# A change to a kernel

A Trainium2 kernel in raw Bass. Each change is traced through the code before it is run; then its result is given, and at the end why.

## The inputs

From the reference program:

~~~python
D_MODEL = 1024
BATCH = 1
SEQ = 2048
DEPTH = 1
N_MIXERS = 2
NORM_EPS = 1e-6
GLA_HEADS = 4
GLA_DK = D_MODEL // 2
GLA_DV = D_MODEL
GLA_DK_HEAD = GLA_DK // GLA_HEADS
GLA_DV_HEAD = GLA_DV // GLA_HEADS
GLA_RANK = 16
GLA_TAU = 16.0
GLA_CHUNK = 64
GLA_IN = 2 * GLA_DK + GLA_DV + GLA_RANK + GLA_DV
DSW_HEADS = 16
DSW_HEAD_DIM = D_MODEL // DSW_HEADS
DSW_WIDTH = DSW_HEADS * DSW_HEAD_DIM
DSW_GROUPS = ((128, 1), (512, 4), (2048, 16))
N_GROUPS = len(DSW_GROUPS)
DSW_IN = N_GROUPS * 3 * DSW_WIDTH + DSW_WIDTH
REL_BUCKETS = 32
REL_MAX_DIST = 2048
CTX_LEN = 256
GRID_W = 64
D_MIX = D_MODEL
D_ATTN = D_MIX // 2
D_CONV = D_MIX - D_ATTN
HEAD_DIM = 64
N_Q_HEADS = D_ATTN // HEAD_DIM
N_KV_HEADS = 2
GROUP = N_Q_HEADS // N_KV_HEADS
ROPE_AXIS_DIM = HEAD_DIM // 2
ROPE_THETA = 10000.0
Q_BLOCK = 128
CONV_WIDTH = 31
CONV_PAD = (CONV_WIDTH - 1) // 2
EPS = 1e-6
Q_LO, Q_HI = 0, D_ATTN
K_LO, K_HI = Q_HI, Q_HI + N_KV_HEADS * HEAD_DIM
D_IN = ZC_HI
def setup_inputs(seed=0):
    out = dict(first_inputs(seed))
    for name, value in second_inputs(seed + 1).items():
        if name != "x":
            out[name + "_2"] = value
    return out
def setup_inputs(seed=0):
    import zlib
    import numpy as np
    out = dict(_drawn_inputs(seed))
    spreads = {}
    factors = {'ctx_2': 8.0,
     'b_mod_2': 4.063,
     'norm_w_2': 3.521,
     'q_norm_w_2': 8.0,
     'k_norm_w_2': 8.0,
     'conv_b_2': 8.0,
     'conv_ln_w_2': 4.416,
     'conv_ln_b_2': 8.0,
     'b_pw_2': 8.0}
    for name, (base, spread) in spreads.items():
        noise = np.random.default_rng([zlib.crc32(name.encode()), seed]).standard_normal(out[name].shape)
        drawn = base * np.exp(spread * noise) if base else spread * noise
        out[name] = __import__('jax').numpy.asarray(drawn.astype(out[name].dtype))
    for name, factor in factors.items():
        out[name] = (out[name] * factor).astype(out[name].dtype)
    return out
~~~

## The kernel

This version passes the check below. Parts that the changes do not touch are left out, as marked.

~~~python
from contextlib import ExitStack
import numpy as np
import concourse.bass as bass
from concourse import mybir
F32 = mybir.dt.float32
F32R = mybir.dt.float32r
U32 = mybir.dt.uint32
ALU = mybir.AluOpType
ACT = mybir.ActivationFunctionType
AX_X = mybir.AxisListType.X
ds = bass.ds
P = 128
SEQ, D = 2048, 1024
KT = D // P
TB = 512
NB = SEQ // TB
NT = TB // P
EPS = 1e-6
UP = 1
GLA_H, GLA_DK, GLA_DV, RANK, CHUNK = 4, 128, 256, 16, 64
# ... lines 21 to 27 left out
GROUPS, GROUP_GAP = 4, 32
# ... lines 29 to 54 left out
def modulation(nc, d, keep):
    with ExitStack() as ctx:
# ... lines 57 to 86 left out
        with nc.Block() as block:
            @block.sync
            def _(sp):
# ... lines 90 to 100 left out
                for name, src in (("sel", "sel"), ("reset", "reset"), ("w_alpha", "gla_w_alpha")):
                    sp.dma_start(keep[name][:], d[src]).then_inc(keep["consts"], 16)
            @block.scalar
            def _(act):
# ... lines 105 to 124 left out
                for n in range(NS):
                    act.wait_ge(slab_used, UP + n + 1)
                    for g in range(GROUPS if n < NS - 1 else GROUPS // 2):
                        part = slice(GROUP_GAP * g, GROUP_GAP * g + 1)
                        act.activation(rows[part, WC * n:WC * (n + 1)], bank[n % 2][part, :], ACT.Copy).then_inc(row_copied, 1)
# ... lines 130 to 175 left out
            def _(dve):
                dve.memset(vrows[:], 0.0).then_inc(rows_clear, 1)
                dve.wait_ge(cols_made, UP + 1)
                dve.tensor_copy(cols[:], ps_cols[:]).then_inc(cols_copied, 1)
                dve.wait_ge(tanh_made, UP + 1)
                dve.wait_ge(cols_copied, UP + 1)
                dve.scalar_tensor_tensor(csil[:], ctan[:], 1.0, cols[:, 0:24], ALU.add, ALU.mult).then_inc(mod_step, 1)
                dve.wait_ge(mod_step, UP + 1)
                dve.tensor_scalar(csil[:], csil[:], 0.5, None, ALU.mult).then_inc(silu_made, 1)
                dve.tensor_scalar(keep["half_gn"][:], col("gla_norm_g"), 0.5, None, ALU.mult).then_inc(mod_step, 1)
                for c in range(1, KT):
                    dve.wait_ge(x_squared, UP + c + 1)
                    if c > 1:
                        dve.wait_ge(x_added, UP + c - 1)
                    dve.tensor_tensor(total[:], square[:, 0, :] if c == 1 else total[:], square[:, c % 2, :], ALU.add).then_inc(x_added, 1)
                dve.wait_ge(x_summed, UP + 1)
                dve.tensor_scalar(mean[:], ps_sum[:], 1.0 / D, EPS, ALU.mult, ALU.add).then_inc(x_mean, 1)
                dve.wait_ge(x_rs0, UP + 1)
                newton_rsqrt(dve, root[:], mean[:], step_t[:], x_step, 0)
                dve.wait_ge(x_step, UP + 4)
                for c in range(KT):
                    dve.tensor_tensor(xr[:, c, :], xr[:, c, :], root[:], ALU.mult).then_inc(x_normed, 1)
                dve.wait_ge(slab_used, UP + NS)
                for g in range(GROUPS // 2, GROUPS):
                    part = slice(GROUP_GAP * g, GROUP_GAP * g + 1)
                    dve.tensor_copy(rows[part, WC * (NS - 1):WC * NS], bank[(NS - 1) % 2][part, :]).then_inc(last_copied, 1)
                dve.wait_ge(mods_made, UP + 1)
                dve.tensor_tensor(modv[:, 0, :], ps_mod[:], col("ada_b"), ALU.add).then_inc(mod_step, 1)
                dve.wait_ge(mod_step, UP + 3)
                dve.scalar_tensor_tensor(gains[:, 0, :], modv[:, 0, 8:16], 1.0, col("norm_g"), ALU.add, ALU.mult).then_inc(mod_step, 1)
                dve.wait_ge(mod_step, UP + 4)
                def rest_h(c):
                    dve.wait_ge(h_hi, UP + c + 1)
                    dve.scalar_tensor_tensor(a_lo[:, c, :], xr[:, c, :], modv[:, 0, c:c + 1], a_hi[:, c, :].bitcast(F32), ALU.add, ALU.subtract
                                             ).then_inc(h_lo, 1)
                for c in range(KT):
                    dve.wait_ge(x_normed, UP + c + 1)
                    dve.tensor_scalar(xr[:, c, :], xr[:, c, :], gains[:, 0, c:c + 1], None, ALU.mult).then_inc(x_scaled, 1)
                    if c >= 2:
                        rest_h(c - 2)
                rest_h(KT - 2)
                rest_h(KT - 1)
                dve.wait_ge(h_lo, UP + KT)
def newton_rsqrt(dve, y, v, t, step, n):
    dve.tensor_tensor(t, v, y, ALU.mult).then_inc(step, 1)
    dve.wait_ge(step, UP + n + 1)
    dve.scalar_tensor_tensor(t, t, -0.5, y, ALU.mult, ALU.mult).then_inc(step, 1)
    dve.wait_ge(step, UP + n + 2)
    dve.scalar_tensor_tensor(y, t, 1.5, y, ALU.add, ALU.mult).then_inc(step, 2)
SMALL_STEPS = 14
def small_rsqrt(dve, y, v, t, step, n):
    dve.tensor_scalar(t.bitcast(U32), v.bitcast(U32), 1, None, ALU.logical_shift_right).then_inc(step, 1)
    dve.wait_ge(step, UP + n + 1)
    dve.tensor_scalar(y.bitcast(U32), t.bitcast(U32), -1.0, float(0x5f3759df), ALU.mult, ALU.add).then_inc(step, 1)
    for i in range(3):
        dve.wait_ge(step, UP + n + 2 + 4 * i)
        newton_rsqrt(dve, y, v, t, step, n + 2 + 4 * i)
def gla_block(nc, d, keep):
    NPROJ = 24
# ... lines 235 to 240 stand in the diff
        n = len(LATER_AT) * (b - 1) + LATER_AT.index(j)
        return n if n < len(IN2_COLS) else None
    with ExitStack() as ctx:
        sb, ps, sem = pools(nc, ctx, "gla")
        cols, modv, gains, ident = keep["cols"], keep["modv"], keep["gains"], keep["ident"]
        def col(name):
            at, n = VROWS[name]
            return cols[:, at:at + n]
        a_hi, a_lo = keep["a_hi"], keep["a_lo"]
        xr = keep["xr"]
        o_t = keep["x1"]
        xrc = sb("xrc", [P, 2, TB])
        qk = sb("qk", [P, 2, GLA_H, TB])
        v_tok = sb("v_tok", [P, NT, D])
        zb = sb("zb", [P, GLA_H, TB])
        eb = sb("eb", [P, GLA_H, TB])
        tmp = sb("tmp", [P, 6, TB])
        w_raw = keep["w_raw"]
        w_hi, w_lo = keep["w_hi"][0:3], keep["w_lo"][0:3]
        w2_hi, w2_lo = keep["w_hi"][3], keep["w_lo"][3]
        glr_raw, w_alpha, sel, reset, ones = (keep[n] for n in ("glr_raw", "w_alpha", "sel", "reset", "ones"))
        glr_hi = sb("glr_hi", [P, KT, RANK], F32R)
        glr_lo = sb("glr_lo", [P, KT, RANK], F32R)
        glr_t = sb("glr_t", [RANK, TB])
        qe, qb, ke, kd, kdt, att = (sb(n, [P, GLA_H, P]) for n in ("qe", "qb", "ke", "kd", "kdt", "att"))
        dec = sb("dec", [P, GLA_H, 2])
        s_in = sb("s_in", [P, 2, GLA_H, GLA_DV])
        s_mid = sb("s_mid", [P, GLA_H, GLA_DV])
        on = sb("on", [P, D])
        ost = sb("ost", [P, 4, GLA_H])
        G = [ps(f"bank_g{i}", [P, TB]) for i in range(2)]
        T = [ps(f"bank_t{i}", [P, TB]) for i in range(2)]
        A = ps("bank_a", [P, TB])
        KV = ps("bank_kv", [P, TB])
        O = ps("bank_o", [P, 2, TB])
        def kv_at(h, c):
            return ((KV, T[1]), (A, T[0]))[h // 2][c][:, GLA_DV * (h % 2):GLA_DV * (h % 2 + 1)]
        scores_seen = sem("scores_seen")
        consts, glr_split, cleared = keep["consts"], sem("glr_split"), sem("cleared")
        x_sq, x_added, x_summed, x_mean, x_ln, x_rs0, x_step, x_scaled = (
            sem(n) for n in ("x_sq", "x_added", "x_summed", "x_mean", "x_ln", "x_rs0", "x_step", "x_scaled"))
        h_hi, h_lo = keep["h_hi"], keep["h_lo"]
        x_landed = [sem(f"x_landed{i}") for i in range(2)]
        xr_landed = [sem(f"xr_landed{i}") for i in range(2)]
        w_landed = keep["w_landed"]
        pair_landed = [sem(f"pair_landed{s}") for s in range(3)]
        w_kept = [sem(f"w_kept{s}") for s in range(3)]
        w2_rounded, w2_rest, w2_kept = sem("w2_rounded"), sem("w2_rest"), sem("w2_kept")
        w_rounded, w_rest, proj, proj_out = sem("w_rounded"), sem("w_rest"), sem("proj"), sem("proj_out")
        glr_done, glr_copied, z, zc, zstep, la, scan = (
            sem(n) for n in ("glr_done", "glr_copied", "z", "zc", "zstep", "la", "scan"))
        vt, v_copied = sem("vt"), sem("v_copied")
        dif, exps, qs_dve, qs_pool = sem("dif"), sem("exps"), sem("qs_dve"), sem("qs_pool")
        a_done, kd_done, kdt_copied, at_done = sem("a_done"), sem("kd_done"), sem("kdt_copied"), sem("at_done")
        kv, smid, snew, o_done = sem("kv"), sem("smid"), sem("snew"), sem("o_done")
        osq, oms, ors_step, on_done, ot, ot_copied = (
            sem(n) for n in ("osq", "oms", "ors_step", "on_done", "ot", "ot_copied"))
# ... lines 298 to 301 left out
        u_sq, u_added, u_sum, u_ms, u_ln, u_rs0, u_step, u_scaled, u_hi_made, u_lo_made, u_stored = (
            sem(n) for n in ("u_sq", "u_added", "u_sum", "u_ms", "u_ln", "u_rs0", "u_step", "u_scaled", "u_hi_made", "u_lo_made",
                             "u_stored"))
        u_mean, u_root = on[:, 0:TB], on[:, TB:2 * TB]
        u_early, pair_early = keep["u_early"], keep["pair_early"]
        WC = TB
        NS = 3 * D // WC
        csil, group_sum = keep["csil"], keep["group_sum"]
        wslab = (v_tok[:].rearrange("p t n -> p (t n)").rearrange("p (k n) -> p k n", k=KT), o_t)
        mod_row = [on[0:GROUP_ROWS, WC * i:WC * (i + 1)] for i in range(2)]
        mod_bank, mod_at = T[1], O[:, 0, 0:6 * KT].rearrange("p (j v) -> p j v", v=2)
        slab_landed = [sem(f"slab_landed{i}") for i in range(2)]
        rows_clear, slab_used, row_copied, row_turned, mod_step = (
            sem(n) for n in ("rows_clear", "slab_used", "row_copied", "row_turned", "mod_step"))
        w_in = d["gla_w_in"].rearrange("(k p) n -> p k n", p=P)
        w_out = d["gla_w_out"].rearrange("(k p) n -> p k n", p=P)
        x_t = d["x_t"].rearrange("(c p) t -> p c t", p=P)
        h1t = d["h1t"].rearrange("(c p) t -> p c t", p=P)
        u_of = {part: d[part].rearrange("(c p) t -> p c t", p=P) for part in ("u_hi", "u_lo")}
        def tok(t):
            return slice(P * t, P * (t + 1))
        nc.all_engine_barrier()
        with nc.Block() as block:
            @block.sync
            def _(sp):
                def load_raw(n):
                    g, col0 = n // 4, P * (n % 4)
                    src, at = (w_in, g * TB) if g < 4 else (w_in, g * TB + RANK) if g < 6 else (w_out, (g - 6) * TB)
                    if n >= 2:
                        sp.wait_ge(w_rest, UP + n - 1)
                    sp.dma_start(w_raw[n % 2][:], src[:, :, at + col0:at + col0 + P]).then_inc(w_landed[n % 2], 16)
                def keep_split(n):
                    sp.wait_ge(w_rest, UP + n + 1)
                    for part, tile in (("w1_hi", w_hi[n % 3]), ("w1_lo", w_lo[n % 3])):
                        sp.dma_start(d[part][n], tile[:].rearrange("p k n -> p (k n)").bitcast(F32)).then_inc(w_kept[n % 3], 16)
                def load_pair(n):
                    j = n % NW
                    sp.wait_ge(proj, UP + n - 2)
                    if n < NW + 3:
                        sp.wait_ge(w_kept[n % 3], UP + 32 * (n // 3))
                    if n < 2 * NW:
                        sp.wait_ge(w_kept[j % 3], UP + 32 * (j // 3 + 1))
                    for part, tile in (("w1_hi", w_hi[n % 3]), ("w1_lo", w_lo[n % 3])):
                        sp.dma_start(tile[:].rearrange("p k n -> p (k n)").bitcast(F32), d[part][j]).then_inc(pair_landed[n % 3], 16)
                w_in2 = d["w_in_2"].rearrange("(k p) n -> p k n", p=P)
                def load_later(m):
                    if m >= 2:
                        sp.wait_ge(w2_rest, UP + m - 1)
                    else:
                        sp.wait_ge(w_rest, UP + NW - 1 + m)
                    sp.dma_start(w_raw[m % 2][:], w_in2[:, :, IN2_COLS[m]:IN2_COLS[m] + P]).then_inc(w_landed[m % 2], 16)
                def keep_later(m):
                    sp.wait_ge(w2_rest, UP + m + 1)
                    for part, tile in (("w2_hi", w2_hi), ("w2_lo", w2_lo)):
                        sp.dma_start(d[part][m], tile[:].rearrange("p k n -> p (k n)").bitcast(F32)).then_inc(w2_kept, 16)
                def load(n):
                    if n < NW:
# ... lines 359 to 368 stand in the diff
                def load_early_u():
                    for half in range(2):
                        chunks = slice(4 * half, 4 * half + 4)
                        for part, dst in (("u_hi", a_hi), ("u_lo", a_lo)):
                            sp.dma_start(dst[:, chunks, :].bitcast(F32), u_of[part][:, chunks, 0:TB]).then_inc(u_early[half], 16)
                def store_h1(b):
                    sp.wait_ge(h1, UP + b * 8 + 8)
                    sp.dma_start(h1t[:, :, ds(b * TB, TB)], o_t[:]).then_inc(h1_stored, 16)
                for b in range(NB):
                    for j in range(NW):
                        if b == 0:
                            keep_split(j)
                        load(b * NW + j + 2)
                        if b == 0 and j == NW - 1:
                            load_later(0)
                        m = later_tile(b, j)
                        if m is not None and m + 1 < len(IN2_COLS):
                            load_later(m + 1)
                        m = later_tile(b, j - 2)
                        if m is not None:
                            keep_later(m)
                        c = j - 23
                        if 0 <= c < KT:
                            sp.wait_ge(x1, UP + b * 8 + max(c - 1, 0))
                            sp.dma_start(xrc[:, c % 2, :], x_t[:, c, b * TB:(b + 1) * TB]).then_inc(xr_landed[c % 2], 16)
                            if c in (1, 2) and b + 1 < NB:
                                half = slice(4 * (c - 1), 4 * c)
                                sp.wait_ge(y_lo, UP + b * 8 + 4 * c)
# ... lines 397 to 409 stand in the diff
                load_early_pair(0)
                sp.wait_ge(proj, UP + NB * NW)
                load_early_u()
                load_early_pair(1)
            @block.gpsimd
            def _(pool):
                pool.memset(att[:], 0.0).then_inc(cleared, 1)
                pool.memset(s_in[:, 0, :, :], 0.0).then_inc(cleared, 1)
                def later_rest(b, j):
                    m = later_tile(b, j)
                    if m is not None:
                        pool.wait_ge(w2_rounded, UP + m + 1)
                        pool.tensor_tensor(w2_lo[:], w_raw[m % 2][:], w2_hi[:].bitcast(F32), ALU.subtract).then_inc(w2_rest, 1)
                def ahead(n):
                    later_rest(n // NW, n % NW)
                    if n + 1 < NW:
                        pool.wait_ge(w_rounded, UP + n + 2)
                        pool.tensor_tensor(w_lo[(n + 1) % 3][:], w_raw[(n + 1) % 2][:], w_hi[(n + 1) % 3][:].bitcast(F32),
                                           ALU.subtract).then_inc(w_rest, 1)
                def decay_k(b, t):
                    u = b * PER + t
                    pool.wait_ge(exps, UP + u * 5 + 2)
                    pool.wait_ge(a_done, UP + u)
                    pool.tensor_tensor(ke[:], qk[:, 1, :, tok(t)], tmp[:, 1, :].rearrange("p (h i) -> p h i", h=4), ALU.mult).then_inc(qs_pool, 1)
                    pool.wait_ge(exps, UP + u * 5 + 4)
                    pool.wait_ge(kd_done, UP + u)
                    pool.tensor_tensor(kd[:], qk[:, 1, :, tok(t)], tmp[:, 3, :].rearrange("p (h i) -> p h i", h=4), ALU.mult).then_inc(qs_pool, 1)
                ahead(-1)
                for b in range(0, NB):
                    for g in range(0, 3):
                        for s in range(4):
                            ahead(b * NW + g * 4 + s)
                    for s in range(4):
                        ahead(b * NW + 12 + s)
                        if s == 2:
                            decay_k(b, 0)
                    for t in range(PER):
                        ahead(b * NW + 16 + 2 * t)
                        if t + 1 < PER:
                            decay_k(b, t + 1)
                        ahead(b * NW + 17 + 2 * t)
                    for g in range(0, 2):
                        for s in range(4):
                            ahead(b * NW + 24 + g * 4 + s)
            @block.tensor
            def _(pe):
                def gemm(group, s, banks=G, first_wait=None, between=None):
                    m = group * 4 + s
                    hi, lo = w_hi[m % 3], w_lo[m % 3]
                    if m < NW:
                        pe.wait_ge(w_rest, UP + m + 1)
                    else:
                        pe.wait_ge(pair_landed[m % 3], UP + 32 * (m // 3 - (NW - m % 3 + 2) // 3 + 1))
                    for k in range(KT):
                        if k == BETWEEN_AT and between is not None:
                            between()
                        if first_wait is not None:
# ... lines 467 to 608 left out
            def _(act):
# ... lines 610 to 657 left out
                def decays(b, t):
# ... lines 659 to 663 left out
                    for n, (src, scale) in enumerate(((eb[:, :, tok(0)], 1 / 16), (eb[:, :, tok(0)], -1 / 16),
                                                      (zb[:, :, tok(t)], 1 / 16), (eb[:, :, tok(1)], 1 / 16))):
                        act.activation(tmp[:, n, :].rearrange("p (h i) -> p h i", h=4), src, ACT.Exp, scale=scale).then_inc(exps, 1)
# ... lines 667 to 677 left out
                for b in range(0, NB):
# ... lines 679 to 684 left out
                                       scale=float(GLA_DK) ** -0.5 if j < 4 else 1.0).then_inc(proj_out, 1)
                        if b == 0 and 1 <= j < NS - 1:
                            act.wait_ge(slab_used, UP + j)
                            load_slab(j + 1)
                        if b:
                            if j == 0:
                                rsqrt_x1(b - 1)
                            if j in (1, 2):
                                for c in range(4 * (j - 1), 4 * j):
                                    square_h1(b - 1, c)
                            if j == 4:
                                root_of_h(b - 1)
                            if j in (5, 6):
                                for c in range(4 * (j - 5), 4 * (j - 4)):
                                    round_u(b - 1, c)
                    at0 = VROWS["gla_b_alpha"][0]
                    for h, bank in enumerate((O[:, 0, :], O[:, 1, :], A[:], KV[:])):
                        act.wait_ge(z, UP + b * 4 + h + 1)
                        act.activation(zb[:, h, :], bank, ACT.Identity, bias=cols[:, at0 + h:at0 + h + 1]).then_inc(zc, 1)
                    for j in range(8):
                        round_next(b * 8 + 2 + j // 4, j % 4)
                        if j == 6:
                            decays(b, 0)
                        if j >= 2:
                            act.wait_ge(vt, UP + b * 8 + j - 1)
                        act.wait_ge(proj, UP + b * NW + 8 + j + 1)
                        act.activation(tmp[:, 4 + j % 2, :], G[j % 2][:], ACT.Copy).then_inc(proj_out, 1)
                        if j == 0:
                            act.wait_ge(zc, UP + b * 4 + 4)
                            act.wait_ge(h1, UP + b * 8)
                            act.activation(eb[:], zb[:], ACT.Abs).then_inc(zstep, 1)
                        if j == 1:
                            act.wait_ge(zstep, UP + b * 3 + 1)
                            act.activation(eb[:], eb[:], ACT.Exp, scale=-1.0).then_inc(zstep, 1)
                        if j == 2:
                            act.wait_ge(zstep, UP + b * 3 + 2)
                            act.activation(eb[:], eb[:], ACT.Ln, bias=1.0).then_inc(zstep, 1)
                    def copy_kdt(t):
                        act.wait_ge(kd_done, UP + b * PER + t + 1)
                        act.activation(kdt[:].rearrange("p h i -> p (h i)"), KV[:], ACT.Copy).then_inc(kdt_copied, 1)
                    copy_kdt(0)
                    for t in range(PER):
                        u = b * PER + t
                        act.wait_ge(ot, UP + u * 2)
                        for h in range(GLA_H):
                            act.wait_ge(o_done, UP + u * 4 + 2 + h // 2 * 2)
                            act.activation(on[:, GLA_DV * h:GLA_DV * (h + 1)], O[:, h // 2, GLA_DV * (h % 2):GLA_DV * (h % 2 + 1)],
                                           ACT.Square, accum_out=ost[:, 0, h:h + 1]).then_inc(osq, 1)
                        round_next(b * 8 + 4 + t // 2, 2 * (t % 2))
                        act.wait_ge(ors_step, UP + u * SMALL_STEPS + SMALL_STEPS)
                        act.wait_ge(osq, UP + u * 4 + 4)
                        for h in range(GLA_H):
                            act.activation(on[:, GLA_DV * h:GLA_DV * (h + 1)], O[:, h // 2, GLA_DV * (h % 2):GLA_DV * (h % 2 + 1)],
                                           ACT.Copy, scale=ost[:, 2, h:h + 1]).then_inc(on_done, 1)
                        if t + 1 < PER:
                            decays(b, t + 1)
                        for i in range(2):
# ... lines 742 to 748 stand in the diff
                                                   ACT.Copy).then_inc(ot_copied, 1)
                                if t + 1 < PER:
                                    copy_kdt(t + 1)
                            act.wait_ge(proj, UP + b * NW + 16 + r + 1)
                            if r >= 2:
                                act.wait_ge(r_done, UP + b * 8 + r - 1)
                            act.activation(tmp[:, 4 + r % 2, :], G[r % 2][:], ACT.Tanh, scale=0.5).then_inc(tanh_r, 1)
                    act.wait_ge(proj, UP + b * NW + NPROJ)
                    for c in range(KT):
                        act.wait_ge(y_done, UP + b * 8 + c + 1)
                        act.activation(a_hi[:, c, :], xr[:, c, :], ACT.Copy).then_inc(y_hi, 1)
                    def square_x1(c):
                        act.wait_ge(x1, UP + b * 8 + c + 1)
                        if c >= 2:
                            act.wait_ge(sq_added, UP + b * (KT - 1) + max(c - 2, 1))
                        act.activation(tmp[:, c % 2, :], o_t[:, c, :], ACT.Square).then_inc(sq, 1)
                    for c in range(KT):
                        round_next(b * 8 + 6 + c // 4, c % 4)
                        if c and b + 1 < NB:
                            square_x1(c - 1)
                        if c in (3, 4) and b + 1 < NB:
                            squares_of_x(b + 1, c - 3)
                        if c == 5 and b + 1 < NB:
                            root_of_x(b + 1)
                    if b + 1 < NB:
                        for c in range(KT):
                            round_h(b + 1, c)
                        square_x1(KT - 1)
            @block.vector
            def _(dve):
                def add_squares_of_x(b, chunks):
                    for c in chunks:
                        dve.wait_ge(x_sq, UP + (b - 1) * 8 + c + 1)
                        if c == 1:
                            dve.wait_ge(exps, UP + b * PER * 5)
                        else:
                            dve.wait_ge(x_added, UP + (b - 1) * (KT - 1) + c - 1)
                        dve.tensor_tensor(eb[:, 2, :], tmp[:, 2, :] if c == 1 else eb[:, 2, :], tmp[:, 2 + c % 2, :], ALU.add).then_inc(x_added, 1)
                def mean_of_x(b):
                    dve.wait_ge(x_summed, UP + b)
                    dve.tensor_scalar(eb[:, 0, :], O[:, 1, :], 1.0 / D, EPS, ALU.mult, ALU.add).then_inc(x_mean, 1)
                def newton_of_x(b):
                    dve.wait_ge(x_rs0, UP + b)
                    newton_rsqrt(dve, eb[:, 1, :], eb[:, 0, :], eb[:, 2, :], x_step, (b - 1) * 4)
                    dve.wait_ge(x_step, UP + b * 4)
                def scale_x(b, chunks):
                    for c in chunks:
                        dve.scalar_tensor_tensor(xr[:, c, :], xr[:, c, :], gains[:, 0, c:c + 1], eb[:, 1, :], ALU.mult, ALU.mult).then_inc(x_scaled, 1)
                def split_h(b):
                    for c in range(KT):
                        dve.wait_ge(h_hi, UP + b * 8 + c + 1)
                        dve.scalar_tensor_tensor(a_lo[:, c, :], xr[:, c, :], modv[:, 0, c:c + 1], a_hi[:, c, :].bitcast(F32),
                                                 ALU.add, ALU.subtract).then_inc(h_lo, 1)
                def norm_x1(b):
                    dve.wait_ge(sqs, UP + b + 1)
                    dve.tensor_scalar(eb[:, 0, :], O[:, 0, :], 1.0 / D, EPS, ALU.mult, ALU.add).then_inc(tv, 1)
                    dve.wait_ge(trs0, UP + b + 1)
# ... lines 806 to 815 left out
                def split_u(b):
# ... lines 817 to 824 left out
                    def rest_of_u(c):
                        dve.wait_ge(u_hi_made, UP + b * 8 + c + 1)
                        dve.scalar_tensor_tensor(xr[:, c, :].bitcast(F32R), xr[:, c, :], modv[:, 1, c:c + 1], o_t[:, c, :],
                                                 ALU.add, ALU.subtract).then_inc(u_lo_made, 1)
# ... lines 829 to 855 left out
                def copy_row(n):
# ... lines 857 to 859 left out
                    for g in range(GROUPS):
                        part = slice(GROUP_GAP * g, GROUP_GAP * g + 2)
                        dve.tensor_copy(mod_row[n % 2][part, :], mod_bank[part, :]).then_inc(row_copied, 1)
# ... lines 863 to 870 left out
                dve.wait_ge(mod_step, UP + 4)
                for b in range(0, NB):
                    if b:
                        norm_x1(b - 1)
                        split_u(b - 1)
                    for j in range(8):
                        if j == 6:
                            decay_q(b, 0)
                        dve.wait_ge(vt, UP + b * 8 + j + 1)
                        dve.tensor_copy(v_tok[:, :, tok(j)], T[j % 2][:].rearrange("p (t i) -> p t i", t=NT)).then_inc(v_copied, 1)
                        if j == 2:
                            dve.wait_ge(zstep, UP + b * 3 + 3)
                            dve.scalar_tensor_tensor(eb[:], zb[:], 0.0, eb[:], ALU.min, ALU.subtract).then_inc(la, 1)
                            dve.wait_ge(la, UP + b + 1)
                        if j == 3:
                            for h in range(GLA_H):
                                dve.tensor_tensor_scan(zb[:, h, :], reset[:], eb[:, h, :], 0.0, ALU.mult, ALU.add).then_inc(scan, 1)
                        if j == 4:
                            dve.wait_ge(scan, UP + b * 4 + 4)
                            logdiffs(b, 0)
                    def mask_scores(t):
                        dve.wait_ge(cleared, UP + 2)
                        dve.wait_ge(a_done, UP + b * PER + t + 1)
                        dve.sem_inc(scores_seen, 1)
                        dve.copy_predicated(att[:], sel[:].rearrange("p (h i) -> p h i", h=1).broadcast_to([P, GLA_H, P]),
                                            A[:].rearrange("p (h i) -> p h i", h=4)).then_inc(at_done, 1)
                    def gate_y(c):
                        dve.scalar_tensor_tensor(xr[:, c, :], xr[:, c, :], keep["half_gn"][:, c % 2:c % 2 + 1], o_t[:, c, :],
                                                 ALU.mult, ALU.mult).then_inc(y_done, 1)
                    mask_scores(0)
                    for t in range(PER):
                        u = b * PER + t
                        dve.wait_ge(exps, UP + u * 5 + 5)
                        for h in range(GLA_H):
                            dve.wait_ge(kv, UP + u * 4 + 2 + h // 2 * 2)
                            dve.scalar_tensor_tensor(s_mid[:, h, :], s_in[:, t % 2, h, :], dec[:, h, 0:1], kv_at(h, 0),
                                                     ALU.mult, ALU.add).then_inc(smid, 1)
                        for h in range(GLA_H):
                            dve.wait_ge(smid, UP + u * 4 + h + 1)
                            dve.scalar_tensor_tensor(s_in[:, 1 - t % 2, h, :], s_mid[:, h, :], dec[:, h, 1:2], kv_at(h, 1),
                                                     ALU.mult, ALU.add).then_inc(snew, 1)
                        if t + 1 < PER:
                            logdiffs(b, t + 1)
                        dve.wait_ge(osq, UP + u * 4 + 4)
                        dve.tensor_scalar(ost[:, 1, :], ost[:, 0, :], 1.0 / GLA_DV, EPS, ALU.mult, ALU.add).then_inc(oms, 1)
                        dve.wait_ge(oms, UP + u + 1)
                        small_rsqrt(dve, ost[:, 2, :], ost[:, 1, :], ost[:, 3, :], ors_step, u * SMALL_STEPS)
                        if t + 1 < PER:
                            decay_q(b, t + 1)
                        for i in range(2):
                            r = 2 * t + i
                            if i == 1 and t + 1 < PER:
                                mask_scores(t + 1)
                            if r == 7:
                                dve.wait_ge(ot_copied, UP + b * 8 + 8)
                                dve.wait_ge(r_done, UP + b * 8 + 7)
                                for c in range(7):
# ... lines 928 to 934 stand in the diff
                        dve.tensor_tensor(a_lo[:, c, :], xr[:, c, :], a_hi[:, c, :].bitcast(F32), ALU.subtract).then_inc(y_lo, 1)
                    rest_of_y(0)
                    dve.wait_ge(r_done, UP + b * 8 + 8)
                    gate_y(7)
                    for c in range(1, KT):
                        rest_of_y(c)
                    def add_squares(c):
                        dve.wait_ge(sq, UP + b * 8 + c + 1)
                        if c == 1:
                            dve.wait_ge(exps, UP + (b + 1) * PER * 5)
                        else:
                            dve.wait_ge(sq_added, UP + b * (KT - 1) + c - 1)
                        dve.tensor_tensor(eb[:, 3, :], tmp[:, 0, :] if c == 1 else eb[:, 3, :], tmp[:, c % 2, :], ALU.add).then_inc(sq_added, 1)
                    def add_x(c):
                        dve.wait_ge(proj, UP + b * NW + NPROJ + c + 1)
                        dve.wait_ge(xr_landed[c % 2], UP + b * 64 + 16 * (c // 2) + 16)
                        dve.scalar_tensor_tensor(o_t[:, c, :], G[c % 2][:], modv[:, 0, 16 + c:17 + c], xrc[:, c % 2, :],
                                                 ALU.mult, ALU.add).then_inc(x1, 1)
                    for c in range(KT - 1):
                        add_x(c)
                        if c >= 2 and b + 1 < NB:
                            add_squares(c - 1)
                        if b + 1 < NB:
                            if c == 3:
                                add_squares_of_x(b + 1, range(1, 4))
                            if c == 4:
                                add_squares_of_x(b + 1, range(4, KT))
                                mean_of_x(b + 1)
                            if c == 5:
                                newton_of_x(b + 1)
                                scale_x(b + 1, range(0, 4))
                            if c == 6:
                                scale_x(b + 1, range(4, KT))
                    if b + 1 < NB:
                        split_h(b + 1)
                    add_x(KT - 1)
                    if b + 1 < NB:
                        add_squares(KT - 2)
                        add_squares(KT - 1)
                dve.wait_ge(x1, UP + 8 * NB)
HD, NQH, NKV = 64, 8, 2
KEYS, CTX = SEQ + 256, 256
TAPS, PAD = 31, 15
LAG = 16
CONV_AT = TB + LAG
def projections(nc, d, keep):
    NW = 22
    RING = 4
    NCH = 4
    NTAP = NCH * TAPS
    LATE = 4
    OWN = [[7] * 7 + [6] * 3 + [5] * 2 + [4, 3, 3, 4, 4, 5]] * 2 + [[7] + [6] * 8 + [7] + [6] * 2 + [5] * 2 + [4] * 4] + [
        [8, 8, 8, 7, 8, 7, 8, 7, 8, 7] + [7, 7, 6, 6, 6, 6, 5, 5]]
    def taps_of_turn(b, j):
        if j >= LATE:
            done = sum(OWN[b][:j - LATE])
            return [(b, m) for m in range(done, done + OWN[b][j - LATE])]
# ... lines 992 to 997 left out
    with ExitStack() as ctx:
# ... lines 999 to 1004 left out
        UB = 2 * LAG
# ... lines 1006 to 1074 left out
        with nc.Block() as block:
            @block.sync
            def _(sp):
# ... lines 1078 to 1080 left out
                for dst, src in ((head_sum[:], "head_sum"), (spread_raw, "head_spread"), (ones[:], "ones"), (conv_rows, "conv_w_2")):
                    sp.dma_start(dst, d[src]).then_inc(consts, 16)
                def load_u(b):
                    for part, dst in (("u_hi", u_hi), ("u_lo", u_lo)):
                        sp.dma_start(dst[b % 2][:].bitcast(F32), d[part].rearrange("(c p) t -> p c t", p=P)[:, :, b * TB:(b + 1) * TB]
# ... lines 1086 to 1099 left out
                def store_q(b, i):
                    sp.wait_ge(q_done, UP + b * 5 + i + 1)
                    dst = (d["qt"][P * i:P * (i + 1), ds(b * TB, TB)] if i < 4 else
                           d["kt"][:, ds(b * TB + CTX, TB)])
                    sp.dma_start(dst, qraw[:, i, :]).then_inc(q_stored, 16)
                for b in range(NB):
# ... lines 1106 to 1108 left out
                    for dst, src in ((cos, "cos"), (sin, "sin")):
                        sp.dma_start(dst[:], d[src][:, ds(b * TB, TB)]).then_inc(cs_landed, 16)
                    for j in range(NW):
                        if j == 4 and b:
                            sp.wait_ge(taps, UP + b * NTAP)
                            sp.dma_start(conv_y[:, 2:4, ds(b * TB, TB)], conv_acc[:, 2:4, 0:TB]).then_inc(conv_stored[1], 16)
                        if j == 17:
                            sp.wait_ge(taps, UP + b * NTAP + NTAP // 2)
                            sp.dma_start(conv_y[:, 0:2, ds((b + 1) * TB, window(b))], conv_acc[:, 0:2, 0:window(b)]).then_inc(conv_stored[0], 16)
# ... lines 1118 to 1127 left out
                        if j == 16:
                            sp.wait_ge(v_out, UP + b + 1)
                            sp.dma_start(vtok[:, ds(b * NT + CTX // P, NT), :], vout).then_inc(v_stored, 16)
                        if 16 <= j < 21:
                            swap_q(b, j - 16)
                        if j >= 14:
                            i = j - 14
                            sp.wait_ge(z_done, UP + b * 8 + i + 1)
                            dst = d["za" if i < 4 else "zc"][P * (i % 4):P * (i % 4 + 1), ds(b * TB, TB)]
# ... lines 1137 to 1271 left out
            def _(act):
# ... lines 1273 to 1281 left out
                def load_pair(n):
                    j = n % NW
                    for part, tile in (("w2_hi", w_hi[n % RING]), ("w2_lo", w_lo[n % RING])):
                        act.dma_start(tile[:].rearrange("p k n -> p (k n)").bitcast(F32), d[part][j]).then_inc(pair_landed[n % RING], 16)
# ... lines 1286 to 1391 left out
            def _(dve):
# ... lines 1393 to 1408 left out
                def tap(b, m):
                    c, k = m // (2 * TAPS) * 2 + m % 2, m % (2 * TAPS) // 2
                    src = conv_in[:, c, ds(b * TB + (UB - LAG - PAD + k), window(b))]
                    acc = conv_acc[:, c, 0:window(b)]
                    if k == 0:
                        dve.tensor_scalar(acc, src, conv_w[:, c, 0:1], None, ALU.mult).then_inc(taps, 1)
                    else:
                        dve.wait_ge(taps, UP + b * NTAP + m - 1)
                        dve.scalar_tensor_tensor(acc, src, conv_w[:, c, k:k + 1], acc, ALU.mult, ALU.add).then_inc(taps, 1)
# ... lines 1418 to 1438 left out
                for b in range(NB):
                    for j in range(NW):
                        if j < 8 and j % 2:
# ... lines 1442 to 1444 left out
                            dst = conv_in[:, j // 2, ds(b * TB + UB, TB)]
# ... lines 1446 to 1509 left out
def attention(nc, d, keep):
# ... lines 1511 to 1523 left out
    with ExitStack() as ctx:
# ... lines 1525 to 1541 left out
        S = [ps(f"bank_s{i}", [P, TB]) for i in range(SBANKS)]
# ... lines 1543 to 1595 left out
        with nc.Block() as block:
            @block.sync
            def _(sp):
                sp.dma_start(ones[:], d["ones"]).then_inc(ones_landed, 16)
                def load_q(i, s):
                    row, col = (i // NB) * HD, (i % NB) * TB
                    for half in range(2):
                        sp.dma_start(q_raw[s][HD * half:HD * (half + 1), :], d["qt"][ds(row, HD), ds(col, TB)]).then_inc(q_landed[s], 16)
# ... lines 1604 to 1619 left out
                def body(i, s, g, before, after):
# ... lines 1621 to 1625 left out
                    for n in tiles_in(i):
# ... lines 1627 to 1632 left out
                        src = (d["w_pw_2"].rearrange("(k p) n -> p k n", p=P)[:, 2 * n:2 * n + 2, :] if n < 2 else
                               d["w_out_2"][P * (n - 2):P * (n - 1), :])
                        dst = w_raw[n % 2].rearrange("p (k n) -> p k n", k=2) if n < 2 else w_raw[n % 2]
                        sp.dma_start(dst, src).then_inc(w_landed[n % 2], 16)
# ... lines 1637 to 1639 left out
                    if before is not None:
                        sp.wait_ge(o_done, UP + i)
                        sp.dma_start(d["att"][ds(((i - 1) // NB) * HD, HD), ds(((i - 1) % NB) * TB, TB)], o_out[:]).then_inc(o_stored, 16)
# ... lines 1643 to 1969 left out
def output(nc, d, keep):
    NC = 4
    TILES = NC + KT
    with ExitStack() as ctx:
# ... lines 1974 to 2003 left out
        with nc.Block() as block:
            @block.sync
            def _(sp):
# ... lines 2007 to 2011 left out
                with sp.Fori(0, NB) as b:
# ... lines 2013 to 2015 left out
                    sp.dma_start(y[:], y_src[:, :, ds(nxt * TB + CONV_AT, TB)]).then_inc(y_landed, 16)
                    sp.wait_ge(gated, UP + 8 * b + 4)
                    sp.sem_inc(loads_begun, 1)
                    sp.dma_start(at[:], tiles("att")[:, :, ds(nxt * TB, TB)]).then_inc(at_landed, 16)
                    sp.wait_ge(f_lo_done, UP + 8 * b + 8)
                    sp.sem_inc(loads_begun, 1)
                    sp.dma_start(z[:, 0:NC, :], tiles("za")[:, :, ds(nxt * TB, TB)]).then_inc(za_landed, 16)
                    sp.dma_start(z[:, NC:KT, :], tiles("zc")[:, :, ds(nxt * TB, TB)]).then_inc(zc_landed, 16)
                    for c in range(KT):
                        sp.wait_ge(x_out, UP + 8 * b + c + 1)
                        sp.sem_inc(loads_begun, 1)
                        sp.dma_start(d["out"][P * c:P * (c + 1), ds(b * TB, TB)], h1[:, c, :]).then_inc(stored, 16)
                    sp.wait_ge(stored, UP + 16 * KT * b + 16 * KT)
                    sp.sem_inc(loads_begun, 1)
                    sp.dma_start(h1[:], tiles("h1t")[:, :, ds(nxt * TB, TB)]).then_inc(h1_landed, 16)
# ... lines 2031 to 2034 left out
            def _(pe):
                def sums(b, bank, ready, src, done):
                    pe.wait_ge(ready, UP + (b + 1) * (NC - 1))
                    pe.matmul(bank[:], ones[:], src, start=True, stop=True).then_inc(done, 1)
# ... lines 2039 to 2266 left out
~~~

## The check

Each version is built for the chip and then run in the instruction-level simulator with its race detector on. The run must end, and the outputs must be finite and agree with the reference within bounds. A version can fail by a data race, a semaphore race, a deadlock, NaN or inf, wrong values, a read of memory that it has not written, or a refusal by the build. The simulator fills memory that was never written with NaN and refuses most reads of bytes that still belong to an earlier tile. The race detector takes semaphore waits and drains, with what follows from them, as order. Queue order serves between TensorE's matmuls and transposes, except in the row-tile case below; on another engine it does not order a compute instruction's write after an earlier compute instruction's read, whatever the distance. It also counts as data races, when nothing orders them, two engines on one PSUM bank and 32-partition quadrant, reads included; two matmuls from different row tiles of one tiling mode into one bank and quadrant; and two Pool instructions in which different Q7 cores both read or both write the same 16 partitions, the cores being counted from each operand's start partition. A wait on an engine's compute instruction covers its earlier compute instructions. Most reads of SBUF or PSUM bytes last written under another tensor's name are refused, padding included.

## Change 1, to the kernel above

~~~diff
--- before.py
+++ after.py
@@ -235,6 +235,7 @@
     NW = NPROJ + KT
     PER = NT
     LATER_AT = (0, 3, 6, 9, 12, 15, 24, 28)
+    U_AT = {9: (0, 1), 10: (2, 3), 11: (4,), 12: (5,), 13: (6,), 14: (7,)}
     def later_tile(b, j):
         if not b or j not in LATER_AT:
             return None
@@ -359,10 +360,10 @@
                         load_raw(n)
                     elif n < NB * NW:
                         load_pair(n)
-                def store_u(b):
-                    sp.wait_ge(u_lo_made, UP + b * 8 + 8)
+                def store_u(b, c):
+                    sp.wait_ge(u_lo_made, UP + b * 8 + c + 1)
                     for part, src in (("u_hi", o_t), ("u_lo", xr)):
-                        sp.dma_start(u_of[part][:, :, ds(b * TB, TB)], src[:]).then_inc(u_stored, 16)
+                        sp.dma_start(u_of[part][:, c, ds(b * TB, TB)], src[:, c, :]).then_inc(u_stored, 16)
                 def load_early_pair(n):
                     for part, tile in (("w2_hi", keep["w_hi"][n]), ("w2_lo", keep["w_lo"][n])):
                         sp.dma_start(tile[:].rearrange("p k n -> p (k n)").bitcast(F32), d[part][n]).then_inc(pair_early[n], 16)
@@ -397,13 +398,14 @@
                                 sp.dma_start(xr[:, half, :], x_t[:, half, (b + 1) * TB:(b + 2) * TB]).then_inc(x_landed[c - 1], 16)
                         if j == 3 and b:
                             store_h1(b - 1)
-                        if j == 9 and b:
-                            store_u(b - 1)
+                        if j in U_AT and b:
+                            for c in U_AT[j]:
+                                store_u(b - 1, c)
                         if j == 20 and b == NB - 1:
                             sp.wait_ge(w2_kept, UP + 32 * len(IN2_COLS))
                             load_early_pair(3)
                 sp.wait_ge(h1_stored, UP + 16 * (NB - 1))
-                sp.wait_ge(u_stored, UP + 32 * (NB - 1))
+                sp.wait_ge(u_stored, UP + 32 * KT * (NB - 1))
                 sp.wait_ge(proj, UP + NB * NW - 2)
                 load_early_pair(2)
                 sp.wait_ge(proj, UP + NB * NW - 1)
@@ -742,7 +744,7 @@
                             r = 2 * t + i
                             if i == 1:
                                 round_next(b * 8 + 4 + t // 2, 2 * (t % 2) + 1)
-                                act.wait_ge(u_stored, UP + b * 32)
+                                act.wait_ge(u_stored, UP + b * 32 * KT)
                                 for half in range(2):
                                     act.wait_ge(ot, UP + u * 2 + half + 1)
                                     act.activation(o_t[:, 4 * half:4 * half + 4, tok(t)], T[half][:].rearrange("p (c i) -> p c i", c=4),
@@ -928,7 +930,7 @@
                                     gate_y(c)
                             dve.wait_ge(tanh_r, UP + b * 8 + r + 1)
                             if r == 0:
-                                dve.wait_ge(u_stored, UP + b * 32)
+                                dve.wait_ge(u_stored, UP + b * 32 * KT)
                             dve.scalar_tensor_tensor(xr[:, r, :], tmp[:, 4 + r % 2, :], 1.0, G[r % 2][:], ALU.add, ALU.mult).then_inc(r_done, 1)
                     def rest_of_y(c):
                         dve.wait_ge(y_hi, UP + b * 8 + c + 1)
~~~

### Trace

1. Hunks in order.
 - Hunk 1 adds `U_AT`, mapping `j` 9..14 to chunks.
 - Hunk 2 gives `store_u` a chunk `c`. Its wait drops from `b * 8 + 8` to `b * 8 + c + 1`, and its two DMAs move `[P, TB]` slices of `o_t` and `xr` into `u_hi` and `u_lo`.
 - Hunk 3 issues the stores at `j in U_AT` and changes the final SP wait on `u_stored` to `UP + 32 * KT * (NB - 1)`.
 - Hunk 4 changes the ACT wait before the `o_t` copies to `UP + b * 32 * KT`.
 - Hunk 5 changes the DVE wait before `xr[:, 0, :]` is rewritten to the same value.

2. Chunk coverage. `U_AT` gives 0,1 at 9; 2,3 at 10; then 4, 5, 6 and 7 at 11, 12, 13 and 14. That is eight chunks, each once. The guard `and b` gives calls for b = 1, 2, 3, that is stores of blocks 0, 1, 2, as `store_u(b - 1)` did. `U_AT` sits in `gla_block` beside `LATER_AT`, so the nested function sees it.

3. Counts. Each `store_u` call issues two DMAs of 16, so 32; a block adds 8 * 32 = 256 = 32 * KT. With base `UP` = 1, block 0's stores end at 257, block 1's at 513, block 2's at 769. ACT and DVE wait for 1 at b=0 (nothing stored yet), 257 at b=1, 513 at b=2 and 769 at b=3. The last SP wait is 1 + 256 * 3 = 769. All three consumers were updated, and every one asks for the complete total of a block.

4. Could a partial total be met by the wrong DMAs? The Trainium skill's DMA page warns that DMAs in flight on one semaphore can fill each other's counts. Up to sixteen stores may be in flight here. At b=1 the only increments possible are block 0's sixteen, and 257 needs all of them. Block 1's stores need `u_lo_made` >= 1 + 8 + c + 1, produced in `split_u(1)`, which DVE runs in its b=2 pass after its own `r == 0` wait of b=1. ACT's wait is also earlier: block 1's `rest_of_u` needs `u_hi_made` from `round_u(b - 1, c)` in ACT's b=2 pass. No overshoot can satisfy 257 early; the same holds for 513 and 769.

5. Is chunk c ready when its store starts? The `u_lo` source is written by `dve.scalar_tensor_tensor(xr[:, c, :].bitcast(F32R), ... o_t[:, c, :], ALU.add, ALU.subtract).then_inc(u_lo_made, 1)`. One increment per chunk, all from DVE. For b=1, c=0 SP waits for 2; middle c=3 waits 5; c=7 waits 9. For block 2, c=7 waits 1+16+8=25. The calls to `rest_of_u` lie in lines left out; its wait `UP + b * 8 + c + 1` on ACT's counter fits ascending order, as does ACT's `for c in range(4 * (j - 5), 4 * (j - 4))`.

6. The `u_hi` source is `o_t[:, c, :]`, written by ACT in `round_u`. DVE waits `u_hi_made` >= `UP + b * 8 + c + 1` before the instruction that raises `u_lo_made`, so SP's wait on DVE carries ACT's write with it. That closes the read side of both DMAs per chunk.

7. Does an early store overlap later work on the same bytes? While chunk 0 is stored, ACT and DVE work on chunks 1 to 7 of `o_t` and `xr`, which are other columns. `rest_of_u(c)` is the last printed writer of chunk c before the reuse. A later whole-tensor write within `split_u` would matter; the rest of that body is left out, and the printed part is strictly per chunk.

8. Reuse side. `o_t` is next written by ACT's `o_t[:, 4 * half:4 * half + 4, tok(t)]`, directly behind the 257/513/769 wait. `xr[:, r, :]` is next written by DVE at r=0 behind its wait; r=1..7 follow on DVE, hence covered. The SP load into `xr` at c = 1, 2 waits for `y_lo`, which follows `r_done`. The writes of `add_x` into `o_t` follow on DVE's own wait.

9. Does a later SP DMA lose an order the block-wide wait at `j == 9` gave? Loads at j=10..14 go into `w_hi`, `w_lo` and `w_raw` after waits on `proj`, `pair_landed`-side counters or `w2_rest`; none touches `o_t`, `xr` or `u_*`. `keep_later` waits on `w2_rest`. By j=14 SP holds the full `u_lo_made` count again, before `xrc` and `xr` loads at j >= 23.

10. Can SP now reach chunk 7 too late, so a cycle forms? At j=14 SP first runs `load(b * NW + 16)`, which waits `proj` >= `UP + b * NW + 14`, and `keep_later` for the tile at j=12, waiting on `w2_rest`. Projection 14 is the sixth value tile. ACT copies all eight in `for j in range(8)` before it reaches the `u_stored` wait at t=0, i=1, and DVE finishes eight `v_tok` copies before r=0. Pool's part `later_rest(b, 12)` runs at `ahead(b * NW + 12)`, ahead of `decay_k(b, 0)`. The rounding of that tile is in lines left out, but ACT's `round_next` calls for group 2 and 3 are in the value loop, also before the wait. Nothing SP needs to reach chunk 7 depends on `u_stored`.

11. Does SP block earlier on `u_lo_made`? At j=9 it needs only chunks 0 and 1, less than before. `split_u(b - 1)` precedes the value copies on DVE and needs ACT's steps at query/key tiles 0..6, whose weights SP issued by j=4. No cycle.

12. Shapes. `u_of[part][:, c, ds(b * TB, TB)]` is `[128, 512]`, and `src[:, c, :]` is `[128, 512]`; both F32 as before, partitions outermost, rows of 2 KiB contiguous. HWDGE on SP with 128 partitions is legal, and descriptors are far below 65,535 per engine. The set of eight chunks writes the same DRAM bytes once each.

13. The DRAM readback in `load_early_u` comes after SP's wait for 769, and block 0's stores lie within it. Nothing found survives. The riskiest new access is the early store of `o_t[:, 0, :]` while ACT and DVE still split later chunks; it is closed by `sp.wait_ge(u_lo_made, UP + b * 8 + c + 1)` behind DVE's wait on `u_hi_made`. The forecast is a pass, with the unprinted remainder of `split_u` as the remaining doubt.

Verdict before the run: it passes the check (chance of passing: 92 in 100).

### Result

The version passed the check. It also gave the right result on a Trainium2 chip.

## Why change 1 passed

A near version failed with a data race:

~~~text
RaceCondition: Single-core race (core 0)
WRITE(mid_x1) without proper synchronization with prior op READ(mid_x1) that updates gla_u_stored to 241, but this WRITE only waited on gla_u_stored >= 225. The prior op is SDMA packets on HWDGE queue of SP (qSPDynamicHW) engines 0,1,2,3,4,5,6,7,8,9,10,11,12,13,14,15 (#182 on engine 0).
Prior Instruction I-830 :  SP DMACopy wait:S[gla_u_lo_made]>=9 out=[dt.float32@scratch_u_hi_set+1835008:[[2048, 128], [1, 512]]] in=[dt.float32@mid_x1_set+3584:[[4096, 128], [1, 512]]] queue=qSPDynamicHW mode=Copy oob_is_err=True cce_op=AluOpType.bypass single_packet=False ant_dge_precooked=True  update:S[gla_u_stored]+=16
[cut]
~~~

From that version to this one:

~~~diff
--- before.py
+++ after.py
@@ -745,5 +745,5 @@
                             if i == 1:
                                 round_next(b * 8 + 4 + t // 2, 2 * (t % 2) + 1)
-                                act.wait_ge(u_stored, UP + b * 32)
+                                act.wait_ge(u_stored, UP + b * 32 * KT)
                                 for half in range(2):
                                     act.wait_ge(ot, UP + u * 2 + half + 1)
@@ -931,5 +931,5 @@
                             dve.wait_ge(tanh_r, UP + b * 8 + r + 1)
                             if r == 0:
-                                dve.wait_ge(u_stored, UP + b * 32)
+                                dve.wait_ge(u_stored, UP + b * 32 * KT)
                             dve.scalar_tensor_tensor(xr[:, r, :], tmp[:, 4 + r % 2, :], 1.0, G[r % 2][:], ALU.add, ALU.mult).then_inc(r_done, 1)
                     def rest_of_y(c):
~~~

The split turns two stores per block into sixteen. `store_u(b, c)` adds 32 to `u_stored` for each chunk, so a block adds 8 * 32 = 256. The easiest break is a consumer still counting 32 per block.

This version waits for `UP + b * 32 * KT` on ACT before it rewrites `o_t`, and on DVE before it rewrites `xr`. With `UP` = 1 that is 257, 513 and 769. Each is the running total up to the end of a block, which the code makes unreachable with any store of that block outstanding.

The near version kept `UP + b * 32`, which is 33 at b=1, the total of one chunk. Its message names the read I-830: the `u_hi` store of chunk 7 of block 0. It waits `gla_u_lo_made` >= 9, its source offset is 3584 = 7 * 512, and its increment brings the count to 241 = 1 + 15 * 16. The racing write into `mid_x1` is not named. It is likely ACT's copy into `o_t[:, 4 * half:4 * half + 4, tok(t)]` with half = 1 at b=1. The reported 225 = 1 + 14 * 16 matches no printed wait; it is likely the bound the detector derived.

The deciding rule is the skill's: the full semaphore count shows that a DMA is complete, an intermediate value does not.

The trace in hindsight. The forecast was right. Steps 3 and 4 decided it: 256 per block, waits of 257, 513 and 769, and no increment of block 1 possible before the waits of b=1. The near run shows the fault those waits prevent.

Step 9 is false where it lists waits on "`pair_landed`-side counters": for these tiles `load_pair` waits on `proj` and, when `n < 2 * NW`, on `w_kept`; it only increments `pair_landed`. The conclusion stands.

Steps 5 and 7 rested on the left-out part of `split_u`, and step 10 on left-out rounding lines. The pass settles these for the simulator: no race and no deadlock was found there.

To carry over. When one DMA store is split into per-chunk stores on the same semaphore, recount the total per block and check that every wait protecting the source buffers' reuse asks for the full new total.
